# A change to a kernel

A Trainium2 kernel in raw Bass. Each change is traced through the code before it is run; then its result is given, and at the end why.

## The inputs

From the reference program:

~~~python
D_MODEL = 1024
BATCH = 1
SEQ = 512
DEPTH = 1
EPS = 1e-6
N_SUB = 3
D_FF = 2816
CHUNK = 64
HG_HEADS = 4
HG_DK = 128
HG_DV = 128
HG_QK = HG_HEADS * HG_DK
HG_WIDTH = HG_HEADS * HG_DV
GLA_HEADS = 4
GLA_DK = 64
GLA_DV = 128
GLA_K = GLA_HEADS * GLA_DK
GLA_V = GLA_HEADS * GLA_DV
GLA_RANK = 16
GLA_NORMALIZER = 16.0
IN_SPLITS = (HG_QK, HG_QK, HG_WIDTH, HG_WIDTH,
             GLA_K, GLA_K, GLA_V, GLA_V, GLA_RANK,
             D_MODEL, D_MODEL)
IN_WIDTH = sum(IN_SPLITS)
IN_OFFSETS = tuple(int(o) for o in np.cumsum(IN_SPLITS)[:-1])
kernel_name = 'hybrid_hgrn2_gla_macaron_adaln'
_drawn_inputs = setup_inputs
def setup_inputs(seed: int = 0) -> dict:
    key = jax.random.key(seed)
    ks = jax.random.split(key, 20)
    D = D_MODEL
    def w(k, shape, fan_in, s=1.0):
        return jax.random.normal(k, shape, jnp.float32) * (s * fan_in ** -0.5)
    return {
        'x': jax.random.normal(ks[0], (BATCH, SEQ, D), jnp.float32),
        'c': jax.random.normal(ks[1], (BATCH, D), jnp.float32),
        'w_ada': w(ks[2], (DEPTH, D, N_SUB * 3 * D), D, 0.5),
        'b_ada': 0.02 * jax.random.normal(ks[3], (DEPTH, N_SUB * 3 * D), jnp.float32),
        'norm_gains': 1.0 + 0.02 * jax.random.normal(ks[4], (DEPTH, N_SUB, D), jnp.float32),
        'ffn1_w_in': w(ks[5], (DEPTH, D, 2 * D_FF), D),
        'ffn1_w_down': w(ks[6], (DEPTH, D_FF, D), D_FF),
        'w_in_mix': w(ks[7], (DEPTH, D, IN_WIDTH), D),
        'w_gk_up': w(ks[8], (DEPTH, GLA_RANK, GLA_K), GLA_RANK),
        'b_gk_up': 0.1 * jax.random.normal(ks[9], (DEPTH, GLA_K), jnp.float32),
        'lb_logits': 0.5 * jax.random.normal(ks[10], (DEPTH + 1, HG_QK), jnp.float32),
        'hg_norm': 1.0 + 0.02 * jax.random.normal(ks[11], (DEPTH, HG_DV), jnp.float32),
        'gla_norm': 1.0 + 0.02 * jax.random.normal(ks[12], (DEPTH, GLA_DV), jnp.float32),
        'w_up_hg': w(ks[13], (DEPTH, HG_WIDTH, D), HG_WIDTH),
        'w_up_gla': w(ks[14], (DEPTH, GLA_V, D), GLA_V),
        'w_out': w(ks[15], (DEPTH, D, D), D),
        'ffn2_w_in': w(ks[16], (DEPTH, D, 2 * D_FF), D),
        'ffn2_w_down': w(ks[17], (DEPTH, D_FF, D), D_FF),
        'final_norm': 1.0 + 0.02 * jax.random.normal(ks[18], (D,), jnp.float32),
    }
def setup_inputs(seed=0):
    import zlib
    import numpy as np
    out = dict(_drawn_inputs(seed))
    spreads = {}
    factors = {'b_ada': 3.137,
     'norm_gains': 8.0,
     'b_gk_up': 8.0,
     'lb_logits': 8.0,
     'hg_norm': 8.0,
     'gla_norm': 8.0,
     'final_norm': 2.906}
    for name, (base, spread) in spreads.items():
        noise = np.random.default_rng([zlib.crc32(name.encode()), seed]).standard_normal(out[name].shape)
        drawn = base * np.exp(spread * noise) if base else spread * noise
        out[name] = __import__('jax').numpy.asarray(drawn.astype(out[name].dtype))
    for name, factor in factors.items():
        out[name] = (out[name] * factor).astype(out[name].dtype)
    return out
~~~

## The kernel

This version passes the check below. Parts that the changes do not touch are left out, as marked.

~~~python
import concourse.bass as bass
from concourse import mybir
def trunk_program(nc, x, c, w_ada, b_ada, norm_gains, ffn1_w_in, ffn1_w_down, w_in_mix, w_gk_up, b_gk_up,
                  lb_logits, hg_norm, gla_norm, w_up_hg, w_up_gla, w_out, ffn2_w_in, ffn2_w_down,
                  final_norm, out):
    F32, F32R, BF16, I8 = mybir.dt.float32, mybir.dt.float32r, mybir.dt.bfloat16, mybir.dt.int8
    ACT, ALU = mybir.ActivationFunctionType, mybir.AluOpType
    ds = bass.ds
    P = 128
    T = x.shape[1]
    D = x.shape[2]
    DB = D // P
    TT = T // P
    FF = ffn1_w_down.shape[1]
    FB = FF // P
    CW = 256
    NP = FF // CW
    CHUNK = 64
    NC = T // CHUNK
    HEADS = 4
    EPS = 1e-6
    UNIT = DB * CW
    AW = 512
    LN_FLOOR = 2.0 ** -63
# ... lines 25 to 28 left out
    HQ, HF, HI, HG, GQ, GK, GV, GG, GLOW, RHG, RGLA = at
    N_F1IN = 0
    N_F1DOWN = N_F1IN + 2 * NP
    N_MIX = N_F1DOWN + 12
    MIX = [("hf", HF, 0), ("hq", HQ, 0), ("vh", HI, 0), ("gh", HG, 0), ("hf", HF, 1), ("hq", HQ, 1),
           ("vh", HI, 1), ("gh", HG, 1), ("low", GLOW, 0), ("gk", GK, 0), ("gq", GQ, 0), ("vg", GV, 0),
           ("gg", GG, 0), ("vg", GV, 1), ("gg", GG, 1)]
    N_END = N_MIX + len(MIX)
    N_OUT = N_END + 12
    N_F2IN = N_OUT + 4
    N_F2DOWN = N_F2IN + 2 * NP
    N_UNITS = N_F2DOWN + 12
    mix_at = {}
    for j, (kind, _, half) in enumerate(MIX):
        mix_at[kind, half] = j
    RANK = 16
    from contextlib import ExitStack
    ctx = ExitStack()
    with ctx:
        def sb(name, shape, dt=F32):
            return ctx.enter_context(nc.sbuf_tensor(name, shape, dt))
        def sem(name):
            return ctx.enter_context(nc.semaphore(name))
        X = sb("X", [P, DB, T])
        RAW = [sb(f"RAW{s}", [P, UNIT]) for s in range(2)]
        WH = [sb(f"WH{s}", [P, UNIT], F32R) for s in range(2)]
        WL = [sb(f"WL{s}", [P, UNIT], F32R) for s in range(2)]
        S = sb("S", [P, T])
        PT = sb("PT", [P, 124])
        PST = sb("PST", [124, P])
        MOD = sb("MOD", [P, 9 * DB])
        AV = sb("AV", [P, 4, DB])
        GATE = sb("GATE", [P, 3, DB])
        COND = sb("COND", [P, DB])
        IDENT = sb("IDENT", [P, P])
        ONES = sb("ONES", [P, P])
        MASKF = sb("MASKF", [P, 64])
        MASK = sb("MASK", [P, 6, 64], I8)
        MASKD = sb("MASKD", [P, P], I8)
        RST = sb("RST", [P, T], BF16)
# ... lines 69 to 71 left out
        EPST = sb("EPST", [P, 1])
        LB = sb("LB", [P, HEADS])
        OML = sb("OML", [P, HEADS])
        LBD = sb("LBD", [P, HEADS])
        GT = sb("GT", [P, 2, NC])
        FT = sb("FT", [P, 2, NC])
        GKW = sb("GKW", [RANK, 256])
        H_BYTES = DB * T * 4
        ARENA = 106496
        arena = sb("arena", [P, (ARENA + 2 * H_BYTES) // 4])
        base = arena_offset(nc, arena)
        def place(name, shape, offset, dt=F32):
            return nc.alloc_sbuf_tensor_at(name, shape, dt, offset=base + offset)
        HO = ARENA
        HH = place("HH", [P, DB, T], HO, F32R)
        HL = place("HL", [P, DB, T], HO + H_BYTES, F32R)
        OUTT = place("OUTT", [P, TT, D], HO)
        UH = place("UH", [P, FB, T], 0, F32R)
        UL = place("UL", [P, FB, T], FB * T * 4, F32R)
        NT = 2 * FB * T * 4 - 8192
        TN = place("TN", [P, 2, T], NT)
        HFULL = place("HFULL", [P, 2, T], NT + 4096)
        SG = place("SG", [P, 2, T], 2 * FB * T * 4)
        RMS = place("RMS", [P, T], 2 * FB * T * 4)
        ADAW = [place(f"ADAW{s}", [P, 2, AW], 94208 + 4096 * s) for s in range(2)]
        YF = [place(f"YF{s}", [P, T], 94208 + 2048 * s) for s in range(2)]
        ACC = place("ACC", [P, AW], 102400)
        ADA0 = place("ADA0", [P, 4, DB, AW], 0)
        XST = place("XST", [P, TT, D], 65536)
        ACC0 = place("ACC0", [P, 4, AW], HO + 2 * H_BYTES - 4 * AW * 4)
        QHG = place("QHG", [P, HEADS, T], 0)
        KHG = place("KHG", [P, HEADS, T], 8192)
        CHG = place("CHG", [P, HEADS, T], 16384)
        VHG = place("VHG", [P, TT, 512], 24576)
        QGL = place("QGL", [P, 2, T], 32768)
        KGL = place("KGL", [P, 2, T], 36864)
        CGL = place("CGL", [P, 2, T], 40960)
        VGL = place("VGL", [P, TT, 512], 45056)
        GO = place("GO", [P, 2 * HEADS, T], 53248)
        KP = place("KP", [P, 6, T], 69632)
        SC = place("SC", [P, TT * 640], 81920)
        QP = place("QP", [P, 6, T // 2], 92160)
        QU = place("QU", [P, T], 98304)
        KL = place("KL", [P, T], 100352)
        W256 = place("W256", [P, T], 102400)
        W512 = place("W512", [P, T], 104448)
        YH = [place("YHh", [P, HEADS, T], 8192, F32R), place("YHg", [P, HEADS, T], 0, F32R)]
        YL = [place("YLh", [P, HEADS, T], 16384, F32R), place("YLg", [P, HEADS, T], 24576, F32R)]
        MH = place("MH", [P, DB, T], 53248, F32R)
        ML = place("ML", [P, DB, T], 69632, F32R)
        RG = [place(f"RG{s}", [P, 2, T], 86016 + 4096 * s) for s in range(2)]
        PS = ctx.enter_context(nc.psum_tensor("PS", [P, 8, 512], F32))
        PC_C, PC_BADA, PC_GAIN, PC_FINAL, PC_HGN, PC_GLN, PC_BGK, PC_LB = 0, 8, 80, 104, 112, 113, 114, 116
# ... lines 125 to 128 left out
        unit_half = sem("unit_half")
        small_in, x_in, ada0_in, gkw_in = sem("small_in"), sem("x_in"), [sem(f"ada0_in{j}") for j in range(8)], sem("gkw_in")
        ada_in = [sem(f"ada_in{s}") for s in range(2)]
        consts, constd = sem("consts"), sem("constd")
        small_t, small_ready, cond_ready, lb_ready = sem("small_t"), sem("small_ready"), sem("cond_ready"), sem("lb_ready")
        ada_acc, ada_red, mod_ready = sem("ada_acc"), sem("ada_red"), sem("mod_ready")
        xt_done, xready = sem("xt_done"), sem("xready")
        sq_ready, sacc = sem("sq_ready"), sem("sacc")
        ssq_done, v_ready, r_ready, x_ln, x_rms = sem("ssq_done"), sem("v_ready"), sem("r_ready"), sem("x_ln"), sem("x_rms")
        av_ready, t_ready, h_hi, h_lo = sem("av_ready"), sem("t_ready"), sem("h_hi"), sem("h_lo")
        silu_done, umul_done, u_hi, u_lo = sem("silu_done"), sem("umul_done"), sem("u_hi"), sem("u_lo")
        mix_evac = sem("mix_evac")
# ... lines 141 to 149 left out
        dve_self, act_self = sem("dve_self"), sem("act_self")
        LEVELS = [64, 32, 16, 8, 4, 2]
        def slot(n):
            return n % 2
        def raw_count(n):
            return 16 * (n // 2 + 1)
        def blocks(ap, size):
            return ap.rearrange("p (n b) -> p n b", b=size)
        PREPS = [dict(q=QHG[:, h, :], k=KHG[:, h, :], c=CHG[:, h, :]) for h in range(HEADS)] + \
                [dict(q=QGL[:, g, :], k=KGL[:, g, :], c=CGL[:, g, :]) for g in range(2)]
        PREP_NEEDS = [2, 2, 6, 6, 11, 11]
        V_NEEDS = [3, 3, 7, 7, 12, 12, 14, 14]
        G_NEEDS = [4, 4, 8, 8, 13, 13, 15, 15]
        def prep_of(a):
            return a if a < HEADS else HEADS + (a - HEADS) // 2
        def rows_of(a):
            return slice(0, P) if a < HEADS else slice(64 * (a % 2), 64 * (a % 2) + 64)
        def before_prep(p):
            return {1: 0, 2: 1, 3: 2, 4: 3, 5: 5}[p]
        def norm_in(a):
            if a < HEADS:
                return CHG[:, a, :], KHG[:, a, :]
            return QHG[:, a - HEADS, :], VHG[:, a - HEADS, :]
        STAGES_AT = [(29, 30, 31, 32, 34, 39), (41, 43, 45, 46, 48, 51), (60, 61, 62, 63, 65, 70),
                     (78, 79, 81, 84, 86, 89), (96, 97, 98, 99, 102, 110), (103, 104, 105, 106, 112, 117),
                     (115, 116, 118, 119, 121, 125), (122, 123, 124, 126, 128, 131)]
        GK_AT = 80
        ORDER = ("E0 E1 a0 b0 E2 V0 A0 E3 a1 Q0 b1 T0 E4 U0 V1 A1 Q1 E5 T1 a2 U1 b2 E6 V2 A2 E7 Q2 a3 T2 b3 U2 E8 "
                 "V3 G0 G1 A3 E9 Q3 a4 T3 E10 b4 U3 V4 A4 E11 V5 A5 E12 Q4 a5 T4 b5 U4 Q5 E13 V6 T5 A6 U5 E14 Q6 "
                 "V7 T6 A7 U6 S0 Q7 T7 U7").split()
        def mix_banks(j):
            return (2, 3) if j % 2 == 0 else (0, 1)
        small, row = [], 0
        for src in (c.rearrange("a (n p) -> (a n) p", p=P), b_ada.rearrange("a (n p) -> (a n) p", p=P),
                    norm_gains[0].rearrange("g (n p) -> (g n) p", p=P), final_norm.rearrange("(n p) -> n p", p=P),
                    hg_norm, gla_norm, b_gk_up.rearrange("a (n p) -> (a n) p", p=P),
                    lb_logits.rearrange("a (n p) -> (a n) p", p=P)):
            small.append((PST[row:row + src.shape[0], :], src))
            row += src.shape[0]
        block = ctx.enter_context(nc.Block())
        @block.sync
        def _(sp):
            def load(n, nslot, dst_cols, src, wait=None):
                if wait is not None:
                    sp.wait_ge(unit_lo, wait)
                sp.dma_start(dst_cols, src).then_inc(raw_in[nslot], 16)
            def cols(w, col, kb0=0, nk=DB, width=CW):
                return w.rearrange("(k p) n -> p k n", p=P)[:, kb0:kb0 + nk, col] if not isinstance(col, int) \
                    else w.rearrange("(k p) n -> p k n", p=P)[:, kb0:kb0 + nk, col:col + width]
            def raw(n, nk=DB, width=CW):
                return RAW[slot(n)][:, 0:nk * width].rearrange("p (k c) -> p k c", c=width)
            for t in range(TT):
                sp.dma_start(XST[:, t, :], xv[t * P:(t + 1) * P, :]).then_inc(x_in, 16)
            for dst, src in small[len(small) // 2:]:
                sp.dma_start(dst, src).then_inc(small_in, 16)
            ada_rows = ada.rearrange("(k p) n -> p k n", p=P)
            for piece in range(4):
                for half in range(2):
                    ks = slice(4 * half, 4 * half + 4)
                    sp.dma_start(ADA0[:, piece, ks, :], ada_rows[:, ks, piece * AW:(piece + 1) * AW])\
                        .then_inc(ada0_in[2 * piece + half], 16)
            def load_ada(acc, col):
                for j in range(4):
                    sp.wait_ge(ada_acc, acc + 2 * j - 2)
                    sp.dma_start(ADAW[j % 2][:, :, :], ada_rows[:, 2 * j:2 * j + 2, col]).then_inc(ada_in[j % 2], 16)
            w1 = ffn1_w_in[0]
            load(0, 0, raw(0), cols(w1, 0))
            load(1, 1, raw(1), cols(w1, FF))
            load_ada(4 * DB, slice(4 * AW, 5 * AW))
            def load_down(base_n, i, w, last=False):
                for q in range(2):
                    for piece, (kb0, nk) in enumerate(((0, 8), (8, 8), (16, FB - 16))):
                        n = base_n + 3 * q + piece
                        load(n, slot(n), raw(n, nk), cols(w, ds(2 * CW * i + q * CW, CW), kb0, nk), 6 * i + n - 1)
            with sp.Fori(0, NP - 1) as i:
                load(2, 0, raw(2), cols(w1, ds(CW * i + CW, CW)), 2 * i + 1)
                load(3, 1, raw(3), cols(w1, ds(CW * i + CW + FF, CW)), 2 * i + 2)
                load_ada(5 * DB + DB * i, ds(AW * i + 5 * AW, AW))
            for j in range(12):
                n = N_F1DOWN + j
                kb0, nk = ((0, 8), (8, 8), (16, FB - 16))[j % 3]
                load(n, slot(n), raw(n, nk), cols(ffn1_w_down[0], j // 3 * CW, kb0, nk), n - 1)
                if j in (1, 5, 11):
                    piece = NP + 4 + (1, 5, 11).index(j)
                    load_ada(DB * piece, slice(piece * AW, (piece + 1) * AW))
            wm = w_in_mix[0]
            for j, (kind, col, half) in enumerate(MIX):
                n = N_MIX + j
                width = RANK if kind == "low" else CW
                load(n, slot(n), raw(n, DB, width), cols(wm, col + half * CW, width=width), n - 1)
            with sp.Fori(0, 2) as i:
                for q in range(2):
                    n = N_END + 3 * q
                    load(n, slot(n), raw(n), cols(wm, ds(RHG + 2 * CW * i + CW * q, CW)), 6 * i + n - 1)
                    load(n + 1, slot(n + 1), raw(n + 1), cols(wm, ds(RGLA + 2 * CW * i + CW * q, CW)), 6 * i + n)
                    up = raw(n + 2)
                    sp.wait_ge(unit_lo, 6 * i + n + 1)
                    sp.dma_start(up[:, 0:4, :], cols(w_up_hg[0], ds((i + i) * CW + CW * q, CW), 0, 4)).then_inc(raw_in[slot(n)], 16)
                    sp.dma_start(up[:, 4:8, :], cols(w_up_gla[0], ds(2 * CW * i + CW * q, CW), 0, 4)).then_inc(raw_in[slot(n)], 16)
            with sp.Fori(0, 2) as i:
                for q in range(2):
                    n = N_OUT + q
                    load(n, slot(n), raw(n), cols(w_out[0], ds(2 * CW * i + CW * q, CW)), 2 * i + n - 1)
            w2 = ffn2_w_in[0]
            with sp.Fori(0, NP) as i:
                load(N_F2IN, slot(N_F2IN), raw(N_F2IN), cols(w2, ds(CW * i, CW)), 2 * i + N_F2IN - 1)
                load(N_F2IN + 1, slot(N_F2IN + 1), raw(N_F2IN + 1), cols(w2, ds(CW * i + FF, CW)), 2 * i + N_F2IN)
            with sp.Fori(0, 2) as i:
                load_down(N_F2DOWN, i, ffn2_w_down[0])
            for t in range(TT):
                sp.wait_ge(fin_v if t < 2 else fin_a, t % 2 + 1)
                sp.dma_start(out[0, t * P:(t + 1) * P, :], OUTT[:, t, :]).then_inc(out_dma, 16)
            sp.wait_ge(out_dma, 16 * TT)
        def raw_value(n, i_term=0):
            extra = 0
            for q in range(4):
                u = N_END + 3 * q + 2
                if u <= n and slot(u) == slot(n):
                    extra += 1
            return 16 * (n // 2 + 1 + extra) + i_term
        @block.gpsimd
        def _(pool):
# ... lines 272 to 274 left out
            def done(ins):
                cn[0] += 1
                ins.then_inc(consts, 1)
# ... lines 278 to 290 left out
            for b in range(DB):
                pool.wait_ge(sq_ready, b + 1)
                pool.wait_ge(sacc, b + 1)
                nc.gpsimd.tensor_tensor(S[:, :], S[:, :], SG[:, b % 2, :], ALU.add).then_inc(sacc, 1)
            for l, B in enumerate(LEVELS):
                h, nb = B // 2, P // B
# ... lines 297 to 331 left out
        def _(pe):
            mm = nc.tensor.matmul
            def weights(n, width=CW):
                hi = WH[slot(n)][:, :].rearrange("p (k c) -> p k c", c=width)
                lo = WL[slot(n)][:, :].rearrange("p (k c) -> p k c", c=width)
                return hi, lo
            def three(ps, whi, wlo, ahi, alo, start, stop):
                mm(ps, whi, ahi, start=start, stop=False)
                mm(ps, whi, alo, start=False, stop=False)
                return mm(ps, wlo, ahi, start=False, stop=stop)
            def unit(n, value, banks, ahi, alo, kb0=0, nk=DB, first=True, last=True, wait_h=None,
# ... lines 343 to 345 left out
                for k in range(nk):
# ... lines 347 to 350 left out
                    for m in range(max(width // P, 1)):
                        w = slice(m * P, min((m + 1) * P, width))
                        rows = w.stop - w.start
                        ins = three(PS[0:rows, banks[m], :], whi[:, k, w], wlo[:, k, w], ahi[:, kb0 + k, :],
                                    alo[:, kb0 + k, :], first and k == 0, last and k == nk - 1)
                ins.then_inc(unit_done, 1)
            def unit_x(n, value, banks, ahi, alo, kb0=0, nk=DB, first=True):
                pe.wait_ge(unit_lo, value)
                whi, wlo = weights(n)
                for m in range(2):
                    for k in range(nk):
                        w = slice(m * P, (m + 1) * P)
                        ins = three(PS[:, banks[m], :], whi[:, k, w], wlo[:, k, w], ahi[:, kb0 + k, :],
                                    alo[:, kb0 + k, :], first and k == 0, k == nk - 1)
                    ins.then_inc(unit_half if m == 0 else unit_done, 1)
            def unit_v(n, banks, before):
                pe.wait_ge(unit_lo, n + 1)
                whi, wlo = weights(n)
                for t in range(TT):
                    ps = PS[:, banks[t // 2], (t % 2) * CW:(t % 2 + 1) * CW]
                    tok = slice(t * P, (t + 1) * P)
                    for k in range(DB):
                        if k % 4 == 0:
                            before(2 * t + k // 4)
                        mm(ps, HH[:, k, tok], whi[:, k, :], start=k == 0, stop=False)
                        mm(ps, HL[:, k, tok], whi[:, k, :], start=False, stop=False)
                        ins = mm(ps, HH[:, k, tok], wlo[:, k, :], start=False, stop=k == DB - 1)
                ins.then_inc(unit_done, 1)
            def sum_squares(g):
                pe.wait_ge(sacc, 9 * g + 9)
                mm(PS[:, 7, :], ONES[:, :], S[:, :], start=True, stop=True).then_inc(ssq_done, 1)
            pe.wait_ge(consts, 7)
            pe.wait_ge(small_in, 16 * 8)
            nc.tensor.transpose(PS[:, 5, 0:124], PST[:, :], IDENT[0:124, 0:124]).then_inc(small_t, 1)
            pe.wait_ge(x_in, 16 * TT)
            for b in range(DB):
                if b >= 4:
                    pe.wait_ge(xready, b - 3)
                for t in range(TT):
                    ins = nc.tensor.transpose(PS[:, b % 4, t * P:(t + 1) * P], XST[:, t, b * P:(b + 1) * P], IDENT[:, :])
                ins.then_inc(xt_done, 1)
            sum_squares(0)
            for piece in range(4):
                pe.wait_ge(ada_acc, DB * (piece + 1))
                for m in range(4):
                    ins = mm(PS[:, 6, 4 * piece + m:4 * piece + m + 1], ACC0[:, piece, m * P:(m + 1) * P],
                             ONES[:, 0:1], start=True, stop=True)
                ins.then_inc(ada_red, 1)
            def ada_reduce(acc, mod):
                pe.wait_ge(ada_acc, acc)
                pe.wait_ge(mod_ready, mod)
                for m in range(4):
                    ins = mm(PS[:, 6, m:m + 1], ACC[:, m * P:(m + 1) * P], ONES[:, 0:1], start=True, stop=True)
                ins.then_inc(ada_red, 1)
            def ada_reduce_at(at, acc, mod):
                def go(k):
                    if k == at:
                        ada_reduce(acc, mod)
                return go
            def swiglu_in(base_n, which, count, with_ada):
                with pe.Fori(0, count) as i:
                    for half in range(2):
                        n = base_n + half
                        if half == 0:
                            pe.wait_ge(silu_done, 1 + NP * which + i)
                        else:
                            pe.wait_ge(umul_done, 1 + NP * which + i)
                        unit(n, 2 * i + n + 1, (2 * half, 2 * half + 1), HH, HL, wait_h=2 * DB * which if half == 0 else None,
                             before=ada_reduce_at(5, 5 * DB + DB * i, 4 + i) if with_ada and half == 1 else None)
            def down_pair(n0, q, value0, x_value, which, prologue=None):
                banks = (2 * q, 2 * q + 1)
# ... lines 422 to 459 left out
            def score_diagonal(a):
                p, r = prep_of(a), rows_of(a)
                q, k = PREPS[p]["q"], PREPS[p]["k"]
                pe.wait_ge(near_done, 6 * a + 4)
                for t in range(TT):
                    tok = slice(t * P, (t + 1) * P)
                    ins = mm(PS[:, 5, tok], k[r, tok], q[r, tok], start=True, stop=True)
                ins.then_inc(score_done, 1)
# ... lines 468 to 484 left out
            def head_out(a):
                pe.wait_ge(mix_evac, V_NEEDS[a])
                pe.wait_ge(evac_v, a + 1)
                pe.wait_ge(evac_a, 2 * a + 2)
                if a:
                    pe.wait_ge(rs_ln, a)
                vv, hv = (VHG, a) if a < HEADS else (VGL, a - HEADS)
                for s in range(TT):
                    ins = mm(PS[:, 7, s * P:T], vv[:, s, hv * P:(hv + 1) * P], SC[:, s * T + s * P:(s + 1) * T],
                             start=s == 0, stop=s == TT - 1)
                ins.then_inc(pv_done, 1)
            def head_norm(a):
                pe.wait_ge(sq_o, a + 1)
                pe.wait_ge(og_done, a + 1)
                mm(PS[:, 7, :], ONES[:, :], norm_in(a)[0], start=True, stop=True).then_inc(n_done, 1)
            def gk_up():
                pe.wait_ge(gkw_in, 16)
                pe.wait_ge(mix_evac, mix_at["low", 0] + 1)
                pe.wait_ge(evac_a, 2 * HEADS - 3)
                pe.wait_ge(rs_ln, HEADS - 1)
                for g in range(2):
                    ins = mm(PS[:, 6 + g, :], GKW[:, g * P:(g + 1) * P], S[0:RANK, :], start=True, stop=True)
                ins.then_inc(gk_mm, 1)
# ... lines 508 to 539 left out
            for pair in range(DB // 2):
                n = N_END + 3 * pair
                for b in range(2):
# ... lines 543 to 546 left out
                    else:
                        pe.wait_ge(sig_done, 1 + 2 * pair)
                        unit(n + b, n + b + 1, (2 * b, 2 * b + 1), HH, HL)
                pe.wait_ge(y_lo, 2 * HEADS)
                pe.wait_ge(y_hi, 2 * HEADS)
                pe.wait_ge(merge, 1 + 3 * pair)
                pe.wait_ge(unit_lo, n + 3)
                whi, wlo = weights(n + 2)
# ... lines 555 to 561 left out
            def merged(k):
                if k % 2 == 0:
                    pe.wait_ge(m_lo, 2 + k // 2)
                    pe.wait_ge(m_hi, 1 + k // 2)
# ... lines 566 to 579 left out
            def untranspose(b0):
                def go():
                    for b in (b0, b0 + 1):
                        pe.wait_ge(fin_y, b + 1)
                        if b >= 2:
                            pe.wait_ge(fin_ev, b - 1)
                        for t in range(TT):
                            ins = nc.tensor.transpose(PS[:, 4 + b % 2, t * P:(t + 1) * P],
                                                      YF[b % 2][:, t * P:(t + 1) * P], IDENT[:, :])
                        ins.then_inc(fin_t, 1)
                return go
            for i in range(2):
                for q in range(2):
                    n = N_F2DOWN + 3 * q
                    pair = 2 * i + q
                    down_pair(n, q, 6 * i + n + 1, 24 + 2 * pair - 2, 1, untranspose(2 * pair - 2) if pair else None)
            untranspose(6)()
            pe.wait_ge(sacc, 36)
# ... lines 598 to 601 left out
        def _(act):
            A = nc.scalar.activation
            chain = [0]
            def self_wait(ins):
                chain[0] += 1
                ins.then_inc(act_self, 1)
                act.wait_ge(act_self, chain[0])
            for dst, src in small[:len(small) // 2]:
                act.dma_start(dst, src).then_inc(small_in, 16)
            act.dma_start(GKW[:, :], w_gk_up[0]).then_inc(gkw_in, 16)
            def split_hi(n, raw_val, done_val=None, size=UNIT):
                act.wait_ge(raw_in[slot(n)], raw_val)
                if done_val is not None:
                    act.wait_ge(unit_done, done_val)
                A(WH[slot(n)][:, 0:size], RAW[slot(n)][:, 0:size], ACT.Copy).then_inc(unit_hi, 1)
            def down_size(piece):
                return (UNIT, UNIT, (FB - 16) * CW)[piece]
            def square(b, x_val, sq_free, ap=None):
                act.wait_ge(xready, x_val)
                act.wait_ge(sacc, sq_free)
                A(SG[:, b % 2, :], ap, ACT.Square).then_inc(sq_ready, 1)
            def rms(g):
                act.wait_ge(ssq_done, g + 1)
                A(RMS[:, :], PS[:, 7, :], ACT.Ln, bias=EPST[:, 0:1], scale=1.0 / D).then_inc(x_ln, 1)
                act.wait_ge(x_ln, g + 1)
                A(RMS[:, :], RMS[:, :], ACT.Exp, scale=-0.5).then_inc(x_rms, 1)
            def norm_blocks(g):
                act.wait_ge(av_ready, g + 1)
                for b in range(DB):
                    act.wait_ge(t_ready, DB * g + b + 1)
                    if b >= 2:
                        act.wait_ge(h_lo, DB * g + b - 1)
                    a, sh = AV[:, g, b:b + 1], MOD[:, 3 * DB * g + b:3 * DB * g + b + 1]
                    A(HFULL[:, b % 2, :], TN[:, b % 2, :], ACT.Identity, bias=sh, scale=a)
                    A(HH[:, b, :], TN[:, b % 2, :], ACT.Identity, bias=sh, scale=a).then_inc(h_hi, 1)
            tables = [""]
            def exp_ln_tables():
                if tables[0] != "exp_ln":
                    nc.scalar.preload_act_table_set("natural_log_exp_and_others")
                tables[0] = "exp_ln"
            def silu_tables():
                nc.scalar.preload_act_table_set("silu_and_others")
                tables[0] = "silu"
            act.wait_ge(small_ready, 1)
            A(COND[:, :], PT[:, PC_C:PC_C + DB], ACT.Silu).then_inc(cond_ready, 1)
            act.wait_ge(lb_ready, 1)
            A(LB[:, :], LBD[:, :], ACT.Sigmoid).then_inc(cond_ready, 1)
            A(OML[:, :], LBD[:, :], ACT.Sigmoid, scale=-1.0).then_inc(cond_ready, 1)
            exp_ln_tables()
            for b in range(DB):
                act.wait_ge(xt_done, b + 1)
                A(X[:, b, :], PS[:, b % 4, :], ACT.Copy).then_inc(xready, 1)
                square(b, b + 1, max(b, 1), X[:, b, :])
            rms(0)
            split_hi(0, 16)
            split_hi(1, 16)
            norm_blocks(0)
            silu_tables()
            def swiglu_in(base_n, which, count, stop_split=False):
                with act.Fori(0, count) as i:
                    n = base_n
                    act.wait_ge(unit_done, 2 * i + n + 1)
                    act.wait_ge(u_lo, 1 + NP * which + i)
                    A(SG[:, :, :], PS[:, 0:2, :], ACT.Silu).then_inc(silu_done, 1)
                    split_hi(n + 2, 16 * i + raw_value(n + 2), 2 * i + n + 1)
                    split_hi(n + 3, 16 * i + raw_value(n + 3), 2 * i + n + 2)
                    act.wait_ge(umul_done, 1 + NP * which + i + 1)
                    A(UH[:, ds(2 * i, 2), :], SG[:, :, :], ACT.Copy).then_inc(u_hi, 1)
            swiglu_in(N_F1IN, 0, NP)
            def down(base_n, i, x0, sacc0, last=False, final=False):
                for q in range(2):
# ... lines 673 to 677 left out
                    for m in range(2):
# ... lines 679 to 684 left out
                        if final:
                            g = 4 * i + b
                            if g >= 2:
                                act.wait_ge(fin_t, g - 1)
                            A(YF[g % 2][:, :], blk, ACT.Copy, scale=PT[:, PC_FINAL + g:PC_FINAL + g + 1]).then_inc(fin_y, 1)
                            if g >= 2:
                                final_copy(g - 2)
                    if not (last and q == 1):
                        split_hi(n + 2, 16 * 3 * i + raw_value(n + 2), 6 * i + n + 1)
            def final_copy(b):
                act.wait_ge(fin_t, b + 1)
                A(OUTT[:, :, b * P:(b + 1) * P], PS[:, 4 + b % 2, :].rearrange("p (t f) -> p t f", f=P), ACT.Copy)\
                    .then_inc(fin_ev, 1)
# ... lines 698 to 702 left out
            def evacuate(j):
# ... lines 704 to 711 left out
                if kind == "hf":
                    A(CHG[:, two, :], ps, ACT.Sigmoid)
                    A(KHG[:, two, :], ps, ACT.Sigmoid, scale=-1.0).then_inc(mix_evac, 1)
                elif kind == "hq":
                    A(QHG[:, two, :], ps, ACT.Silu).then_inc(mix_evac, 1)
                elif kind == "vh":
                    A(VHG[:, :, half * CW:(half + 1) * CW], toks, ACT.Copy).then_inc(mix_evac, 1)
                elif kind == "vg":
                    A(VGL[:, :, half * CW:(half + 1) * CW], toks, ACT.Copy).then_inc(mix_evac, 1)
                elif kind == "gh":
                    A(GO[:, two, :], ps, ACT.Silu).then_inc(mix_evac, 1)
                elif kind == "gg":
                    A(GO[:, HEADS + 2 * half:HEADS + 2 * half + 2, :], ps, ACT.Silu).then_inc(mix_evac, 1)
                elif kind == "low":
                    A(S[0:RANK, :], PS[0:RANK, mix_banks(j)[0], :], ACT.Copy).then_inc(mix_evac, 1)
                elif kind == "gk":
                    A(KGL[:, :, :], ps, ACT.Copy).then_inc(mix_evac, 1)
                elif kind == "gq":
                    A(QGL[:, :, :], ps, ACT.Copy, scale=64.0 ** -0.5).then_inc(mix_evac, 1)
            def unit_size(n):
                return DB * RANK if n == N_MIX + mix_at["low", 0] else UNIT
            def decays(p):
                exp_ln_tables()
                cc = PREPS[p]["c"]
                if p < HEADS:
                    act.wait_ge(mix_evac, PREP_NEEDS[p])
                    A(cc, cc, ACT.Ln, bias=LB[:, p:p + 1], scale=OML[:, p:p + 1]).then_inc(logf, 1)
                act.wait_ge(cum, p + 1)
                if p:
# ... lines 741 to 746 left out
            def near_factors(p):
                exp_ln_tables()
                act.wait_ge(diffs, 12 * p + 6)
                A(QP[:, :, :], QP[:, :, :], ACT.Exp).then_inc(exps, 1)
                for l, B in enumerate(LEVELS):
                    act.wait_ge(diffs, 12 * p + 7 + l)
                    kk = blocks(KP[:, l, :], B)[:, :, 0:B // 2]
                    A(kk, kk, ACT.Exp).then_inc(exps, 1)
            def copy_far(a):
                act.wait_ge(score_done, 6 * a + 5)
                act.wait_ge(evac_v, a + 1)
                diag = SC[:, :].rearrange("p (i x) -> p i x", x=5 * P)
                A(diag[0:64, :, 64:P], PS[0:64, 6, 0:256].rearrange("p (i x) -> p i x", x=64), ACT.Copy)
                A(SC[:, :].rearrange("p (i x) -> p i x", x=2 * T + 2 * P)[:, :, P:2 * P],
                  PS[:, 6, 256:512].rearrange("p (i x) -> p i x", x=P), ACT.Copy).then_inc(evac_a, 1)
                act.wait_ge(score_done, 6 * a + 6)
                A(SC[:, 0:2 * T].rearrange("p (i x) -> p i x", x=T)[:, :, T // 2:T],
                  PS[:, 4, :].rearrange("p (i x) -> p i x", x=T // 2), ACT.Copy).then_inc(evac_a, 1)
            def squares(a):
                act.wait_ge(pv_done, a + 1)
                A(norm_in(a)[0], PS[:, 7, :], ACT.Square).then_inc(sq_o, 1)
            def inverse_rms(a):
                exp_ln_tables()
                act.wait_ge(n_done, a + 1)
                rs = norm_in(a)[1]
                A(rs, PS[:, 7, :], ACT.Ln, bias=EPST[:, 0:1], scale=1.0 / P).then_inc(rs_ln, 1)
                act.wait_ge(rs_ln, a + 1)
                A(rs, rs, ACT.Exp, scale=-0.5).then_inc(rs_ready, 1)
            def output_hi(a):
                act.wait_ge(yf_ready, a + 1)
                A(YH[a // HEADS][:, a % HEADS, :], GO[:, a, :], ACT.Copy).then_inc(y_hi, 1)
            def decay_gla(g):
                exp_ln_tables()
                act.wait_ge(gk_mm, 1)
                if g:
                    act.wait_ge(gk_sub, 2)
                A(S[:, :], PS[:, 6 + g, :], ACT.Abs, bias=PT[:, PC_BGK + g:PC_BGK + g + 1]).then_inc(gk_abs, 1)
                act.wait_ge(gk_abs, g + 1)
                self_wait(A(S[:, :], S[:, :], ACT.Exp, scale=-1.0))
                A(S[:, :], S[:, :], ACT.Ln, bias=ONES[:, 0:1]).then_inc(gk_ln, 1)
            for step in ORDER:
                kind, j = step[0], int(step[1:])
# ... lines 789 to 808 left out
            for pair in range(DB // 2):
                for b in range(2):
                    n = N_END + 3 * pair + b
                    if n > N_END:
                        split_hi(n + 2, raw_value(n + 2), n + 1)
                    act.wait_ge(m_lo, 1 + pair)
                    A(RG[b][:, :, :], PS[:, 2 * b:2 * b + 2, :], ACT.Sigmoid).then_inc(sig_done, 1)
                n = N_END + 3 * pair + 2
                split_hi(n + 2, raw_value(n + 2), n + 1)
                act.wait_ge(merge, 1 + 3 * pair + 3)
                A(MH[:, 2 * pair:2 * pair + 2, :], RG[0][:, :, :], ACT.Copy).then_inc(m_hi, 1)
            tables[0] = "sigmoid"
            exp_ln_tables()
# ... lines 822 to 838 left out
            for t in (2, 3):
                A(OUTT[:, t, :], OUTT[:, t, :], ACT.Copy, scale=R4[:, t:t + 1]).then_inc(fin_a, 1)
        @block.vector
        def _(dve):
            V = nc.vector
            chain = [0]
            def self_wait(ins):
                chain[0] += 1
                ins.then_inc(dve_self, 1)
                dve.wait_ge(dve_self, chain[0])
            def split_lo(n, value, done_val=None, size=UNIT):
                if done_val is not None:
                    dve.wait_ge(unit_done, done_val)
                dve.wait_ge(unit_hi, value)
                s = slot(n)
                V.tensor_tensor(WL[s][:, 0:size], RAW[s][:, 0:size], WH[s][:, 0:size].bitcast(F32), ALU.subtract)\
                    .then_inc(unit_lo, 1)
            def add_square(b, sq_val, acc_val):
                dve.wait_ge(sq_ready, sq_val)
                dve.wait_ge(sacc, acc_val)
                V.tensor_tensor(S[:, :], S[:, :], SG[:, b % 2, :], ALU.add).then_inc(sacc, 1)
            def clear_s():
                V.memset(S[:, :], 0.0).then_inc(sacc, 1)
            def normalise(g, vectors=None, between=None):
                dve.wait_ge(x_rms, g + 1)
                def lo(b):
                    dve.wait_ge(h_hi, DB * g + b + 1)
                    V.tensor_tensor(HL[:, b, :], HFULL[:, b % 2, :], HH[:, b, :].bitcast(F32), ALU.subtract).then_inc(h_lo, 1)
                for b in range(DB):
                    if b >= 2:
                        dve.wait_ge(h_hi, DB * g + b - 1)
                    V.tensor_tensor(TN[:, b % 2, :], X[:, b, :], RMS[:, :], ALU.mult).then_inc(t_ready, 1)
                    if b == 1 and vectors is not None:
                        vectors()
                    if b:
                        lo(b - 1)
                    if b == 4 and between is not None:
                        between()
                lo(DB - 1)
            def scale_vector(g):
                V.scalar_tensor_tensor(AV[:, g, :], MOD[:, 3 * DB * g + DB:3 * DB * g + 2 * DB], 1.0,
                                       PT[:, PC_GAIN + DB * g:PC_GAIN + DB * (g + 1)], ALU.add, ALU.mult).then_inc(av_ready, 1)
            dve.wait_ge(small_t, 1)
            V.tensor_copy(PT[:, :], PS[:, 5, 0:124]).then_inc(small_ready, 1)
            dve.wait_ge(small_ready, 1)
            V.tensor_tensor(LBD[:, :], PT[:, PC_LB:PC_LB + HEADS], PT[:, PC_LB + HEADS:PC_LB + 2 * HEADS],
                            ALU.subtract).then_inc(lb_ready, 1)
            dve.wait_ge(cond_ready, 3)
            V.tensor_scalar(LB[:, :], LB[:, :], LN_FLOOR, None, ALU.max).then_inc(lb_ready, 1)
            def ada_term(k, acc_tile, w, acc_val):
                if k == 0:
                    V.tensor_scalar(acc_tile, w, COND[:, 0:1], None, ALU.mult).then_inc(ada_acc, 1)
                else:
                    dve.wait_ge(ada_acc, acc_val)
                    V.scalar_tensor_tensor(acc_tile, w, COND[:, k:k + 1], acc_tile, ALU.mult, ALU.add).then_inc(ada_acc, 1)
            for piece in range(4):
                for k in range(DB):
                    if k % 4 == 0:
                        dve.wait_ge(ada0_in[2 * piece + k // 4], 16)
                    ada_term(k, ACC0[:, piece, :], ADA0[:, piece, k, :], DB * piece + k)
            def vectors0():
                dve.wait_ge(ada_red, 4)
                V.tensor_tensor(MOD[:, 0:2 * DB], PS[:, 6, 0:2 * DB], PT[:, PC_BADA:PC_BADA + 2 * DB], ALU.add)\
                    .then_inc(mod_ready, 4)
                dve.wait_ge(mod_ready, 4)
                scale_vector(0)
                split_lo(0, 1)
            normalise(0, vectors0, between=lambda: split_lo(1, 2))
            def ada_piece(red_val, in_val, acc0):
                dve.wait_ge(ada_red, red_val)
                for k in range(DB):
                    j = k // 2
                    if k % 2 == 0:
                        dve.wait_ge(ada_in[j % 2], in_val + 16 * (j // 2 + 1))
                    ada_term(k, ACC[:, :], ADAW[j % 2][:, k % 2, :], acc0 + k)
            def add_ada_bias(i, piece):
                dve.wait_ge(ada_red, i + piece + 1)
                V.tensor_tensor(MOD[:, ds(4 * i + 4 * piece, 4)], PS[:, 6, 0:4], PT[:, ds(4 * i + PC_BADA + 4 * piece, 4)],
                                ALU.add).then_inc(mod_ready, 1)
            ada_piece(4, 0, 4 * DB)
            def swiglu_in(base_n, which, with_ada):
                with dve.Fori(0, NP) as i:
                    n = base_n
                    split_lo(n + 2, 2 * i + n + 3, 2 * i + n + 1)
# ... lines 923 to 926 left out
                    dve.wait_ge(unit_done, 2 * i + n + 2)
                    V.tensor_tensor(SG[:, :, :], SG[:, :, :], PS[:, 2:4, :], ALU.mult).then_inc(umul_done, 1)
                    split_lo(n + 3, 2 * i + n + 4, 2 * i + n + 2)
                    dve.wait_ge(u_hi, NP * which + i + 1)
# ... lines 931 to 933 left out
            def add_to_x(i, b, bank, gate, x_val=None):
                if isinstance(i, int):
                    xb, gg = X[:, 4 * i + b, :], GATE[:, gate, 4 * i + b:4 * i + b + 1]
                else:
                    xb = X[:, ds(4 * i + b, 1), :].rearrange("p a t -> p (a t)")
                    gg = GATE[:, gate, ds(4 * i + b, 1)]
                V.scalar_tensor_tensor(xb, PS[:, bank, :], gg, xb, ALU.mult, ALU.add).then_inc(xready, 1)
            def down(base_n, i, gate, sq0, sacc0, half0, last=False, ada=False):
                for q in range(2):
# ... lines 943 to 960 left out
            dve.wait_ge(mod_ready, 6)
            self_wait(V.tensor_scalar(GATE[:, 0, :], MOD[:, 2 * DB:3 * DB], 0.5, None, ALU.mult))
            clear_s()
            with dve.Fori(0, 2) as i:
# ... lines 965 to 968 left out
            V.tensor_tensor(MOD[:, 8 * DB + 4:9 * DB], PS[:, 6, 0:4], PT[:, PC_BADA + 8 * DB + 4:PC_BADA + 9 * DB],
                            ALU.add).then_inc(mod_ready, 1)
            dve.wait_ge(mod_ready, NP + 7)
            V.tensor_copy(GATE[:, 1, :], MOD[:, 5 * DB:6 * DB])
            self_wait(V.tensor_scalar(GATE[:, 2, :], MOD[:, 8 * DB:9 * DB], 0.5, None, ALU.mult))
            def decays(p):
                k, cc = PREPS[p]["k"], PREPS[p]["c"]
                if p < HEADS:
                    dve.wait_ge(mix_evac, PREP_NEEDS[p])
                    V.tensor_scalar(k, k, OML[:, p:p + 1], None, ALU.mult)
                    dve.wait_ge(logf, p + 1)
                V.tensor_tensor_scan(cc, RST[:, :], cc, 0.0, ALU.mult, ALU.add).then_inc(cum, 1)
                dve.wait_ge(cum, p + 1)
                tot = blocks(cc, CHUNK)[:, :, CHUNK - 1:CHUNK]
# ... lines 983 to 991 left out
                V.tensor_copy(GT[:, 1, 2:6:3], t1[:, 3:5])
                self_wait(V.tensor_tensor(GT[:, 1, 1:7:5], t1[:, 2:6:3], t1[:, 3:5], ALU.add))
                V.tensor_tensor(GT[:, 1, 0:8:7], GT[:, 1, 1:7:5], t1[:, 1:7:5], ALU.add).then_inc(gtab, 1)
            def decayed(p):
                q, k = PREPS[p]["q"], PREPS[p]["k"]
                dve.wait_ge(mix_evac, PREP_NEEDS[p])
                dve.wait_ge(exps, 10 * p + 2)
                V.tensor_tensor(QU[:, :], QU[:, :], q, ALU.mult).then_inc(prep, 1)
                V.tensor_tensor(KL[:, :], KL[:, :], k, ALU.mult).then_inc(prep, 1)
                dve.wait_ge(exps, 10 * p + 3)
                dve.wait_ge(prep, 18 * p + 2)
# ... lines 1003 to 1008 left out
                for src, c0 in ((KL, 0), (QU, 4)):
                    cs = slice(c0, c0 + 4)
                    V.tensor_tensor(blocks(W512[:, :], CHUNK)[:, cs, :], blocks(src[:, :], CHUNK)[:, cs, :],
                                    FT[:, 1, cs].unsqueeze(2).to_broadcast([P, 4, CHUNK]), ALU.mult).then_inc(prep, 1)
                for l, B in enumerate(LEVELS):
                    h = B // 2
                    dve.wait_ge(exps, 10 * p + 4)
                    qp = QP[:, l, :].rearrange("p (n h) -> p n h", h=h)
                    V.tensor_tensor(qp, qp, blocks(q, B)[:, :, h:B], ALU.mult).then_inc(prep, 1)
                    dve.wait_ge(exps, 10 * p + 5 + l)
                    kp = blocks(KP[:, l, :], B)[:, :, 0:h]
                    V.tensor_tensor(kp, kp, blocks(k, B)[:, :, 0:h], ALU.mult).then_inc(prep, 1)
            diag = SC[:, :].rearrange("p (i x) -> p i x", x=5 * P)[:, :, 0:P]
            def copy_near(a):
# ... lines 1023 to 1037 left out
            def gate_out(a):
                dve.wait_ge(sq_o, a + 1)
                dve.wait_ge(mix_evac, G_NEEDS[a])
                V.tensor_tensor(GO[:, a, :], GO[:, a, :], PS[:, 7, :], ALU.mult).then_inc(og_done, 1)
            def finish(a):
                gain = PT[:, PC_HGN:PC_HGN + 1] if a < HEADS else PT[:, PC_GLN:PC_GLN + 1]
                dve.wait_ge(og_done, a + 1)
                dve.wait_ge(rs_ready, a + 1)
                V.scalar_tensor_tensor(GO[:, a, :], GO[:, a, :], gain, norm_in(a)[1], ALU.mult, ALU.mult).then_inc(yf_ready, 1)
            def output_lo(a):
                dve.wait_ge(y_hi, a + 1)
                V.tensor_tensor(YL[a // HEADS][:, a % HEADS, :], GO[:, a, :], YH[a // HEADS][:, a % HEADS, :].bitcast(F32),
                                ALU.subtract).then_inc(y_lo, 1)
            def decay_gla(g):
                cc = CGL[:, g, :]
                dve.wait_ge(gk_abs, g + 1)
                V.tensor_scalar(cc, PS[:, 6 + g, :], PT[:, PC_BGK + g:PC_BGK + g + 1], 0.0, ALU.add, ALU.min).then_inc(gk_sub, 1)
                dve.wait_ge(gk_sub, 2 * g + 1)
                dve.wait_ge(gk_ln, g + 1)
                V.tensor_tensor(cc, cc, S[:, :], ALU.subtract).then_inc(gk_sub, 1)
                dve.wait_ge(gk_sub, 2 * g + 2)
                self_wait(V.tensor_scalar(cc, cc, 1.0 / 16.0, None, ALU.mult))
            for step in ORDER:
                kind, j = step[0], int(step[1:])
# ... lines 1062 to 1083 left out
            for pair in range(DB // 2):
                for b in range(3):
                    n = N_END + 3 * pair + b
                    if b == 2:
                        dve.wait_ge(unit_done, n + 1)
                        dve.wait_ge(sig_done, 1 + 2 * pair + 2)
                        for br in range(2):
                            V.tensor_tensor(RG[br][:, :, :], RG[br][:, :, :], PS[:, 4 + 2 * br:6 + 2 * br, :],
                                            ALU.mult).then_inc(merge, 1)
                        dve.wait_ge(merge, 1 + 3 * pair + 2)
                        V.tensor_tensor(RG[0][:, :, :], RG[0][:, :, :], RG[1][:, :, :], ALU.add).then_inc(merge, 1)
                    if n > N_END:
                        split_lo(n + 2, n + 3, n + 1)
                dve.wait_ge(m_hi, pair + 1)
                V.tensor_tensor(ML[:, 2 * pair:2 * pair + 2, :], RG[0][:, :, :],
                                MH[:, 2 * pair:2 * pair + 2, :].bitcast(F32), ALU.subtract).then_inc(m_lo, 1)
            clear_s()
            with dve.Fori(0, 2) as i:
# ... lines 1102 to 1118 left out
            dve.wait_ge(ssq_done, 4)
            V.tensor_scalar(V4[:, :], PS[:, 7, 0:TT], 1.0 / D, EPS, ALU.mult, ALU.add).then_inc(v_ready, 1)
            dve.wait_ge(r_ready, 1)
            dve.wait_ge(fin_ev, DB)
            for t in (0, 1):
                V.tensor_scalar(OUTT[:, t, :], OUTT[:, t, :], R4[:, t:t + 1], None, ALU.mult).then_inc(fin_v, 1)
def arena_offset(nc, arena):
    size = arena.shape[1] * 4
    return (nc.sbuf_base - size) // 32 * 32
_INS = ["x", "c", "w_ada", "b_ada", "norm_gains", "ffn1_w_in", "ffn1_w_down", "w_in_mix", "w_gk_up", "b_gk_up",
        "lb_logits", "hg_norm", "gla_norm", "w_up_hg", "w_up_gla", "w_out", "ffn2_w_in", "ffn2_w_down", "final_norm"]
def kernel(**inputs):
# ... lines 1131 to 1136 left out
    for name in _INS:
        a = _np.ascontiguousarray(inputs[name])
        arrays[f"in_{name}_dram"] = a
        args.append(nc.dram_tensor(f"in_{name}_dram", a.shape, _mybir.dt.from_np(a.dtype), kind="ExternalInput").ap())
    args.append(nc.dram_tensor("out_0_dram", inputs["x"].shape, _mybir.dt.float32, kind="ExternalOutput").ap())
# ... lines 1142 to 1145 left out
~~~

## The check

Each version is built for the chip and then run in the instruction-level simulator with its race detector on. The run must end, and the outputs must be finite and agree with the reference within bounds. A version can fail by a data race, a semaphore race, a deadlock, NaN or inf, wrong values, a read of memory that it has not written, or a refusal by the build. The simulator fills memory that was never written with NaN and refuses most reads of bytes that still belong to an earlier tile.

## Change 1, to the kernel above

~~~diff
--- before.py
+++ after.py
@@ -96,7 +96,7 @@
         ADAW = [place(f"ADAW{s}", [P, 2, AW], 94208 + 4096 * s) for s in range(2)]
         YF = [place(f"YF{s}", [P, T], 94208 + 2048 * s) for s in range(2)]
         ACC = place("ACC", [P, AW], 102400)
-        ADA0 = place("ADA0", [P, 4, DB, AW], 0)
+        ADA0 = place("ADA0", [P, 2, DB, 2 * AW], 0)
         XST = place("XST", [P, TT, D], 65536)
         ACC0 = place("ACC0", [P, 4, AW], HO + 2 * H_BYTES - 4 * AW * 4)
         QHG = place("QHG", [P, HEADS, T], 0)
@@ -203,11 +203,11 @@
             for dst, src in small[len(small) // 2:]:
                 sp.dma_start(dst, src).then_inc(small_in, 16)
             ada_rows = ada.rearrange("(k p) n -> p k n", p=P)
-            for piece in range(4):
-                for half in range(2):
-                    ks = slice(4 * half, 4 * half + 4)
-                    sp.dma_start(ADA0[:, piece, ks, :], ada_rows[:, ks, piece * AW:(piece + 1) * AW])\
-                        .then_inc(ada0_in[2 * piece + half], 16)
+            for pair in range(2):
+                for j in range(DB // 2):
+                    sp.dma_start(ADA0[:, pair, 2 * j:2 * j + 2, :],
+                                 ada_rows[:, 2 * j:2 * j + 2, 2 * AW * pair:2 * AW * (pair + 1)])\
+                        .then_inc(ada0_in[4 * pair + j], 16)
             def load_ada(acc, col):
                 for j in range(4):
                     sp.wait_ge(ada_acc, acc + 2 * j - 2)
@@ -391,7 +391,7 @@
                 ins.then_inc(xt_done, 1)
             sum_squares(0)
             for piece in range(4):
-                pe.wait_ge(ada_acc, DB * (piece + 1))
+                pe.wait_ge(ada_acc, 2 * DB * (piece // 2 + 1) - 1 + piece % 2)
                 for m in range(4):
                     ins = mm(PS[:, 6, 4 * piece + m:4 * piece + m + 1], ACC0[:, piece, m * P:(m + 1) * P],
                              ONES[:, 0:1], start=True, stop=True)
@@ -632,7 +632,8 @@
                     if b >= 2:
                         act.wait_ge(h_lo, DB * g + b - 1)
                     a, sh = AV[:, g, b:b + 1], MOD[:, 3 * DB * g + b:3 * DB * g + b + 1]
-                    A(HFULL[:, b % 2, :], TN[:, b % 2, :], ACT.Identity, bias=sh, scale=a)
+                    if b:
+                        A(HFULL[:, b % 2, :], TN[:, b % 2, :], ACT.Identity, bias=sh, scale=a)
                     A(HH[:, b, :], TN[:, b % 2, :], ACT.Identity, bias=sh, scale=a).then_inc(h_hi, 1)
             tables = [""]
             def exp_ln_tables():
@@ -862,6 +863,11 @@
             def normalise(g, vectors=None, between=None):
                 dve.wait_ge(x_rms, g + 1)
                 def lo(b):
+                    if b == 0:
+                        dve.wait_ge(av_ready, g + 1)
+                        dve.wait_ge(t_ready, DB * g + 1)
+                        self_wait(V.tensor_scalar(HFULL[:, 0, :], TN[:, 0, :], AV[:, g, 0:1],
+                                                  MOD[:, 3 * DB * g:3 * DB * g + 1], ALU.mult, ALU.add))
                     dve.wait_ge(h_hi, DB * g + b + 1)
                     V.tensor_tensor(HL[:, b, :], HFULL[:, b % 2, :], HH[:, b, :].bitcast(F32), ALU.subtract).then_inc(h_lo, 1)
                 for b in range(DB):
@@ -891,11 +897,13 @@
                 else:
                     dve.wait_ge(ada_acc, acc_val)
                     V.scalar_tensor_tensor(acc_tile, w, COND[:, k:k + 1], acc_tile, ALU.mult, ALU.add).then_inc(ada_acc, 1)
-            for piece in range(4):
+            for pair in range(2):
                 for k in range(DB):
-                    if k % 4 == 0:
-                        dve.wait_ge(ada0_in[2 * piece + k // 4], 16)
-                    ada_term(k, ACC0[:, piece, :], ADA0[:, piece, k, :], DB * piece + k)
+                    if k % 2 == 0:
+                        dve.wait_ge(ada0_in[4 * pair + k // 2], 16)
+                    for piece in range(2):
+                        ada_term(k, ACC0[:, 2 * pair + piece, :], ADA0[:, pair, k, AW * piece:AW * (piece + 1)],
+                                 2 * DB * pair + 2 * k - 1 + piece)
             def vectors0():
                 dve.wait_ge(ada_red, 4)
                 V.tensor_tensor(MOD[:, 0:2 * DB], PS[:, 6, 0:2 * DB], PT[:, PC_BADA:PC_BADA + 2 * DB], ALU.add)\
~~~

### Trace

1. Hunks in order.
 - ADA0 goes from `[P, 4, DB, AW]` to `[P, 2, DB, 2 * AW]` at arena offset 0.
 - The sync queue's eight ADA0 loads become pair/j, with semaphores `ada0_in[4 * pair + j]`.
 - PE's wait on `ada_acc` before reading `ACC0[:, piece]` changes.
 - ACT's `norm_blocks` skips the HFULL write for b = 0.
 - DVE's `lo(0)` gains two waits, a `tensor_scalar` into `HFULL[:, 0, :]` and a `self_wait`.
 - DVE's modulation loop becomes pair, k, piece, with new wait values.

2. ADA0 space. The old size is 4·8·512·4 = 65536 bytes per partition; the new one is 2·8·1024·4 = 65536. XST starts at 65536, so the two only touch. HFULL lies at NT + 4096, with NT = 2·22·512·4 − 8192 = 81920, so at 86016 to 90112. XST ends at 81920 and ADAW begins at 94208. Nothing new overlaps.

3. Loads. For pair 0, j = 0 the destination `ADA0[:, 0, 0:2, :]` is [128, 2, 1024] and the source is `ada_rows[:, 0:2, 0:1024]`. For pair 1, j = 3 it is `ADA0[:, 1, 6:8, :]` from `ada_rows[:, 6:8, 1024:2048]`. Shapes match, and all 16 (pair, k) rows are covered once. Indices 4·pair + j run 0..7, each semaphore is used by one DMA and reaches 16. The Trainium skill's DMA page says only the full 16 means the data has landed; DVE waits `ada0_in[4 * pair + k // 2]` for 16 at every even k. k = 0,1 use j = 0 and k = 6,7 use j = 3, so each row is waited for before it is read.

4. Columns. Term (pair, piece) reads `ADA0[:, pair, k, AW * piece:...]`, which is global column 1024·pair + 512·piece = 512·(2·pair + piece). It goes to `ACC0[:, 2 * pair + piece, :]`, the old piece number. `PS[:, 6, 4 * piece + m]` therefore keeps its meaning.

5. Does each accumulation wait for its own predecessor? Increments come in order: term (pair, k, piece) is number 16·pair + 2k + piece + 1. Its predecessor, k − 1, is number 16·pair + 2k − 1 + piece, exactly the value passed.
 - pair 0, k = 1: piece 0 waits 1, piece 1 waits 2.
 - pair 0, k = 7: waits 13 and 14.
 - pair 1, k = 1: waits 17 and 18.
 - pair 1, k = 7: waits 29 and 30.
 At most the other piece's term is outstanding, and it writes a different ACC0 row. k = 0 has no wait and only writes a fresh row. All increments of `ada_acc` come from DVE's in-order queue, so no foreign increment can meet a wait.

6. PE's values: piece 0 gives 16 − 1 + 0 = 15, piece 1 gives 16, piece 2 gives 31, piece 3 gives 32. The last terms are (0,7,0) = 15, (0,7,1) = 16, (1,7,0) = 31 and (1,7,1) = 32. All are exact. The total stays 32 = 4·DB, so `ada_piece(4, 0, 4 * DB)` still waits 33 at k = 1, and `load_ada(4 * DB, ...)` still waits 30, 32, 34, 36. ADAW 0 is reloaded at 34, after terms 33 and 34 read it.

7. Could the reuse of ADA0's or ACC0's bytes now be early? ACC0 covers the last 8192 bytes of HL, blocks 4 to 7. DVE's `vectors0` waits `ada_red` 4 at b == 1, ahead of `lo(4)`, so PE has finished with it. UH and UL overlay ADA0, but their first writes follow norm 0, after DVE consumed ADA0.

8. The new HFULL producer: is TN[0] complete, and are the scalars? For g = 0, at b == 1 DVE has issued TN[0] and TN[1], then runs `vectors()`, which ends in `scale_vector(0)` and `split_lo(0, 1)`, then `lo(0)`. `av_ready` ≥ 1 is supplied by that `scale_vector`; `t_ready` ≥ 1 by TN[0]'s own write. MOD column 0 was written ahead of `wait_ge(mod_ready, 4)`. `split_lo(0, 1)` needs `unit_hi` 1, which ACT issues ahead of `norm_blocks(0)`. No cycle.

9. For g = 1 and 2 the `normalise` calls lie in left-out lines. In the old code `lo(0)` waited for `h_hi` 8g + 1, which ACT gave only after `av_ready` g + 1. So `scale_vector(g)` must precede `lo(0)` in DVE's stream, and the new wait can be met. MOD[:, 24] (piece 6) was written in the FFN1 loop; later DVE waits on `ada_red` follow PE's waits on `mod_ready`, and `av_ready` itself comes after. `t_ready` at 8g + 1 is the first increment of that round, since each round adds eight.

10. Instruction legality. `tensor_scalar` takes an fp32 SBUF input, two [P, 1] fp32 pointer scalars (same dtype, as the Trainium skill's VectorE page asks), and writes fp32 SBUF. All start at partition 0. The argument order matches the printed `V.tensor_scalar(V4[:, :], ..., 1.0 / D, EPS, ALU.mult, ALU.add)`.

11. HFULL[:, 0] orderings.
 - RAW: `self_wait` holds DVE until the write completes, then `HL = HFULL − HH` waits `h_hi` 8g + 1 for ACT's HH[0].
 - WAR onto the next use: ACT at b = 2 waits `h_lo` ≥ 8g + 1, which `lo(0)` posts last.
 - TN[0] is overwritten by DVE at b = 2, after `lo(0)` and after `h_hi` 8g + 1.
 - Against the previous round, the last HFULL[0] reader is DVE's own `lo(6)`; that read followed ACT's write by `h_hi`, and DVE's later `sacc` increments cover it, which DVE's `x_rms` wait follows through `ssq_done`.
 Every direction is held.

12. HFULL's other tenants. For g = 1 the bytes were UL's tail, read by PE's down matmuls; DVE's `x_rms` wait follows `ssq_done`, hence `sacc`, hence the finished down projection. For g = 2 RG[0] sits at 86016 exactly; its last readers are ACT's copy to MH (`m_hi`, waited by DVE) and DVE's own ML subtraction. TN, equally written by DVE, stands under the same waits.

13. Does the extra `self_wait` break the chain? `chain[0]` counts in emission order and each entry increments by one, so a straight stream stays exact. `normalise` takes a Python g for slicing, and unrolled ORDER code uses the same helper. Left-out lines of `down` and `swiglu_in` could hold a `self_wait` in a Fori, but the printed later ones would then already miscount. ACT keeps its separate `act_self`.

14. Values. ACT's affine has a single rounding; DVE's multiply then add may round twice. HH still comes from ACT, and HL is HFULL − HH, so HH + HL follows HFULL within an fp32 rounding for block 0. A difference near 1e-7 relative is harmless.

15. Weighing. No step left a fault. The riskiest new access is DVE's write and immediate read of `HFULL[:, 0, :]`, closed by `self_wait(V.tensor_scalar(HFULL[:, 0, :], ...` and by ACT's `act.wait_ge(h_lo, DB * g + b - 1)`. The interleaved accumulation is closed by `2 * DB * pair + 2 * k - 1 + piece`. The version is expected to pass, with some doubt left for the unseen `normalise` calls.

Verdict before the run: it passes the check (chance of passing: 91 in 100).

### Result

The version passed the check.

## Why change 1 passed

A near version failed with a data race:

~~~text
RaceCondition: Single-core race (core 0)
READ(AV) without proper synchronization with prior op WRITE(AV) which is DVE instruction #39, but this READ is only synchronized with DVE instructions through #38.
Prior Instruction I-4995 : DVE TensorScalarPtr wait:S[mod_ready]>=4 out=[dt.float32@AV_set:[[32, 128], [1, 8]]] in=[dt.float32@MOD_set+8:[[72, 128], [1, 8]], 1, dt.float32@PT_set+80:[[124, 128], [1, 8]]] op0=AluOpType.add reverse0=False op1=AluOpType.mult reverse1=False apply_transpose=False is_tensor_scalar_addr=False is_scalar_tensor_tensor=True is_tensor_tensor_scan=False negate_second_output=False  update:S[av_ready]++1
[cut]
~~~

From that version to this one:

~~~diff
--- before.py
+++ after.py
@@ -865,4 +865,5 @@
                 def lo(b):
                     if b == 0:
+                        dve.wait_ge(av_ready, g + 1)
                         dve.wait_ge(t_ready, DB * g + 1)
                         self_wait(V.tensor_scalar(HFULL[:, 0, :], TN[:, 0, :], AV[:, g, 0:1],
~~~

The place most easily broken is the new `tensor_scalar` in `lo(0)`: DVE now reads `AV[:, g, 0:1]` as a scalar that DVE itself wrote in `scale_vector(g)`. Before the change, in the printed code, only ACT read AV, behind `act.wait_ge(av_ready, g + 1)`. The line that keeps the new read right is `dve.wait_ge(av_ready, g + 1)`.

The near version lacks that line alone. Its message names the prior write as the TensorScalarPtr that reads MOD+8 and PT+80 and updates `av_ready`: `scale_vector(0)`, DVE #39. The read of AV was covered only through #38. The reader is cut, but it must be the new `tensor_scalar`: every other printed read of AV is ACT's, still behind `act.wait_ge(av_ready, g + 1)`. The remaining wait, `t_ready`, covers TN[0], issued earlier than the AV write, and `split_lo(0, 1)`, between the AV write and the read, waits only on `unit_hi`.

The rule, from the message and the Trainium skill's VectorE page: issue order on DVE does not make a same-engine read-after-write safe; a completion semaphore does. That page also measures that one intervening DVE op removes the stale read, and for g = 0 `split_lo(0, 1)` intervenes, so harm to the near version on a chip is unclear (not run). The checker demands the wait regardless.

The trace in hindsight. The forecast was right. Step 8 decided it: it asks whether the scalars are complete and answers with `av_ready` ≥ 1, "supplied by that `scale_vector`". Step 15 nevertheless ranks the HFULL write and its `self_wait` as the riskiest access, not the AV read. Recounted values hold: DVE waits 1, 2, 13, 14, 17, 18, 29, 30; PE waits 15, 16, 31, 32; HFULL at 86016. 

Step 9 inferred the order of the left-out `normalise` and `scale_vector` calls, step 12 used the unseen ends of earlier phases, and step 13 guessed at left-out Fori bodies. The pass settles, for the simulator, the doubt over those calls and the shared `dve_self` count.

To carry over. When an operation moves onto the engine that also produces its scalar operand, check that this engine waits for the producer's completion; a wait on an earlier instruction of the same queue does not cover it.
